# A change to a kernel

A Trainium2 kernel in raw Bass. Each change is traced through the code before it is run; then its result is given, and at the end why.

## The inputs

From the reference program:

~~~python
D_MODEL = 1024
BATCH = 1
SEQ = 512
DEPTH = 2
GRID_W = 64
CTX_LEN = 256
N_MIXERS = 2
D_FF = 4 * D_MODEL
N_MOD = 6
NORM_EPS = 1e-6
MLA_HEADS = 8
MLA_NOPE = 128
MLA_ROPE = 64
MLA_V = 128
MLA_Q_RANK = 384
MLA_KV_RANK = 256
ROPE_BASE = 10000.0
Q_BLOCK = 128
GLA_HEADS = 4
GLA_DK = D_MODEL // 2 // GLA_HEADS
GLA_DV = D_MODEL // GLA_HEADS
GLA_GATE_RANK = 16
GLA_TAU = 16.0
GLA_CHUNK = 64
N_MIXERS_2 = 4
DN_ALPHA = (2.0 * DEPTH) ** 0.25
DN_BETA = (8.0 * DEPTH) ** -0.25
LN_EPS = 1e-5
GDN_HEADS = 8
GDN_DK = D_MODEL // GDN_HEADS
GDN_DV = D_MODEL // GDN_HEADS
GDN_CONV = 4
GDN_CHUNK = 64
RET_HEADS = 4
RET_DK = D_MODEL // RET_HEADS
RET_DV = 2 * D_MODEL // RET_HEADS
RET_CHUNK = 128
RET_ROPE_BASE = 10000.0
GMLP_CHUNK = 128
GMLP_WIDTH = 2 * D_MODEL
GMLP_GROUPS = 8
SB_HEADS = 16
SB_DH = D_MODEL // SB_HEADS
SB_BLOCK = 128
FFN_HIDDEN = ((8 * D_MODEL // 3 + 255) // 256) * 256
FFN_CONV = 3
F32 = jnp.float32
_drawn_inputs = setup_inputs
def setup_inputs(seed=0):
    out = dict(first_inputs(seed))
    for name, value in second_inputs(seed + 1).items():
        if name != "x":
            out[name + "_2"] = value
    return out
def setup_inputs(seed=0):
    import zlib
    import numpy as np
    out = dict(_drawn_inputs(seed))
    spreads = {}
    factors = {'mla_g_q': 8.0,
     'mla_g_kv': 5.35,
     'gla_b_gate': 3.069,
     'gla_g_o': 51.139,
     'cond_b_2': 34.928,
     'ada_b_2': 4.539,
     'ffn_conv_b_2': 8.0,
     'gdn_norm_w_2': 21.352}
    for name, (base, spread) in spreads.items():
        noise = np.random.default_rng([zlib.crc32(name.encode()), seed]).standard_normal(out[name].shape)
        drawn = base * np.exp(spread * noise) if base else spread * noise
        out[name] = jnp.asarray(drawn.astype(out[name].dtype))
    for name, factor in factors.items():
        out[name] = (out[name] * factor).astype(out[name].dtype)
    return out
~~~

## The kernel

This version passes the check below. Parts that the changes do not touch are left out, as marked.

~~~python
import numpy as np
import concourse.bass as bass
from concourse import mybir
from contextlib import ExitStack
ACT = mybir.ActivationFunctionType
ALU = mybir.AluOpType
F32 = mybir.dt.float32
F32R = mybir.dt.float32r
U32 = mybir.dt.uint32
XY = mybir.AxisListType.XY
P = 128
D = 1024
DB = D // P
CTX, SEQ = 256, 512
T = CTX + SEQ
# ... lines 16 to 20 left out
MLA_H, NOPE, ROPE, Q_RANK, KV_RANK = 8, 128, 64, 384, 256
# ... lines 22 to 64 left out
MOD_SLOTS, MOD_Q = 4, 2
MOD_K = DB // MOD_Q
MOD_CHUNKS = 6 * DB
MOD_IT, MOD_UNIT = MOD_CHUNKS // 4, MOD_CHUNKS // 8
# ... lines 69 to 79 left out
class Steps:
    def __init__(self, eng, sem):
        self.eng, self.sem, self.n, self.it, self.per, self.local = eng, sem, 0, None, 0, 0
    def did(self, ins):
        ins.then_inc(self.sem, 1)
        if self.it is None:
            self.n += 1
        else:
            self.local += 1
    def settle(self):
        v = self.n if self.it is None else self.it * self.per + (self.n + self.local)
        self.eng.wait_ge(self.sem, v)
    def enter(self, it, per):
        self.it, self.per, self.local = it, per, 0
    def leave(self, iterations):
        assert self.local == self.per, (self.local, self.per)
        self.n, self.it = self.n + iterations * self.per, None
def first_and_second_block(nc, A, out):
    ctx = ExitStack()
    with ctx:
        def sb(name, shape, dt=F32):
            return ctx.enter_context(nc.sbuf_tensor(name, shape, dt))
        def sem(name):
            return ctx.enter_context(nc.semaphore(name))
        xT = sb("xT", [P, DB, T])
        base_tab = sb("base_tab", [P, 2 * P])
        ident, ones = base_tab[:, 0:P], base_tab[:, P:2 * P]
        tab = sb("tab", [P, 2048])
        cols = sb("cols", [P, VEC_TILES, P])
# ... lines 109 to 114 stand in the diff
        gate1 = sb("gate1", [P, DB, 2, GATE_RANK])
        gate2 = sb("gate2", [GATE_RANK, 2, P])
        w_ab = sb("w_ab", [P, DB, 16])
        a_dt = sb("a_dt", [GDN_H, 3])
        d_row = sb("d_row", [GDN_H, 2, SEQ])
        d_col = sb("d_col", [P, 5, LT, GDN_H])
        with ExitStack() as plain:
            def first(name, shape):
                return plain.enter_context(nc.sbuf_tensor(name, shape, F32))
            hT = first("hT", [P, DB, T])
            arena = first("arena", [P, FFB * T])
            wring = [first(f"wring{s}", [P, 4096]) for s in range(2)]
        x_lo = sb("x_lo", [P, DB, T], F32R)
        hid_hi, hid_lo = sb("hid_hi", [P, DB, T], F32R), sb("hid_lo", [P, DB, T], F32R)
        x_hi = sb("x_hi", [P, DB, T], F32R)
        sb("others", [P, DB, T])
        w_lo, w_hi = [None, None], [None, None]
        for s in range(2):
            w_lo[s], w_hi[s] = sb(f"w_lo{s}", [P, 2048], F32R), sb(f"w_hi{s}", [P, 2048], F32R)
# ... lines 134 to 151 left out
        y_mlp = carve(DB, T)
        relu = sq
# ... lines 154 to 156 left out
        gpad = carve(2, SEQ + 2)
# ... lines 158 to 231 left out
        mod_w = [a.rearrange("p (k n) -> p k n", k=MOD_K)
                 for a in (tab[:, 0:512], tab[:, 512:1024], tab[:, 1024:1536], rstd[:, 0:512])]
        mod_acc = tab[:, 1536:2048].rearrange("p (s v n) -> p s v n", s=2, v=2)
# ... lines 235 to 243 left out
        tab_in, rtab_in = sem("tab_in"), sem("rtab_in")
        gate2_in = sem("gate2_in")
        out_done = sem("out_done")
        w_loaded = [sem(f"w_loaded{s}") for s in range(2)]
# ... lines 248 to 254 stand in the diff
        dve_step, act_step = sem("dve_step"), sem("act_step")
        vec_turned, cols_ready = sem("vec_turned"), sem("cols_ready")
        x_turned, x_moved = sem("x_turned"), sem("x_moved")
        c_ready, e_ready = sem("c_ready"), sem("e_ready")
        ada_done, mod_ready = sem("ada_done"), sem("mod_ready")
# ... lines 260 to 262 left out
        x_ready = sem("x_ready")
        n_sq, n_used = sem("n_sq"), sem("n_used")
        n_std = sem("n_std")
        n_mul, h_ready = sem("n_mul"), sem("h_ready")
# ... lines 267 to 270 left out
        relu_free = sem("relu_free")
# ... lines 272 to 281 left out
        f_conv, f_silu = sem("f_conv"), sem("f_silu")
# ... lines 283 to 317 left out
        def vec(name, i, n):
            t, r, _ = VEC[name]
            return cols[:, t, r + i:r + i + n]
# ... lines 321 to 325 left out
        def piece(phase, it, i, by=1):
# ... lines 327 to 344 left out
        def _(sp):
            def slot_free(stage, it, j):
                g = GROUP0[stage] + j
                if g >= 2:
                    sp.wait_ge(w_used, g + it * GROUPS[stage])
                return g % 2
            def load(stage, it, j, src, k, n):
                s = slot_free(stage, it, j)
                dst = wring[s][:, 0:k * n].rearrange("p (k n) -> p k n", k=k)
                sp.dma_start(dst, src).then_inc(w_loaded[s], 16)
# ... lines 355 to 359 left out
            def in_columns(stage, w, n, k):
# ... lines 361 to 365 left out
                with sp.Fori(0, its) as it:
                    for j in range(2):
                        load(stage, it, j, wv[:, :, bass.ds(it * (2 * n) + j * n, n)], k, n)
            def mod_pieces(phase, it, i):
                for q in range(MOD_Q):
                    s = mod_slot(i, q)
                    sp.wait_ge(mod_used[s], piece(phase, it, i))
                    sp.dma_start(mod_w[s], aw[phase + 1][:, MOD_K * q:MOD_K * (q + 1), bass.ds(
# ... lines 374 to 386 stand in the diff
            def down(stage, w, k, phase=None):
                wv = blocks(w)
                if phase is not None:
                    sp.wait_ge(n_mul, 40)
                with sp.Fori(0, 4) as it:
                    for j in range(2):
                        load(stage, it, j, wv[:, :, bass.ds(it * (2 * P) + j * P, P)], k, P)
                        for i in range(j * MOD_UNIT, (j + 1) * MOD_UNIT if phase is not None else 0):
                            mod_pieces(phase, it, i)
# ... lines 396 to 399 left out
            with sp.Fori(0, MLA_H // 2) as it:
# ... lines 401 to 410 left out
            with sp.Fori(0, GLA_H) as it:
                sp.wait_ge(acc_ready, UNIT0["gla_head"] - UNITS["gla_head"] + 2 + it * UNITS["gla_head"])
                sp.dma_start(gate2[:, :, :], w2[:, :, bass.ds(it * P, P)]).then_inc(gate2_in, 16)
# ... lines 414 to 418 left out
            sp.wait_ge(g_done, GLA_H + 1)
# ... lines 420 to 432 left out
            def ffn(i):
                up = blocks(A["ffn_up_2"][i])
# ... lines 435 to 437 left out
                if i == 0:
                    sp.wait_ge(d_done, GDN_H // 2 + 1)
# ... lines 440 to 451 left out
            for t in range(LT):
                sp.wait_ge(o_moved, t + 1)
                sp.dma_start(out[0, t * P:(t + 1) * P, :], o_tok[:, t, :]).then_inc(out_done, 16)
            sp.wait_ge(out_done, 16 * LT)
        @block.tensor
        def _(pe):
# ... lines 458 to 468 left out
            def block_ready(k, after):
                if after is not None:
                    pe.wait_ge(h_ready, after + k + 1)
# ... lines 472 to 525 left out
            def mod_sum(phase, it, i, nv):
                pe.wait_ge(mod_used[mod_slot(i, MOD_Q - 1)], piece(phase, it, i) + 1)
# ... lines 528 to 633 left out
            def out_proj(stage, x, n, nk, per):
                for j in range(8):
# ... lines 636 to 638 left out
                    linear(unit(stage, j), w, (j % per) * P, x, n, nk).then_inc(acc_ready, 1)
# ... lines 640 to 653 left out
            def mlp(i, n):
# ... lines 655 to 659 left out
                with pe.Fori(0, 4) as it:
                    for u in range(16):
# ... lines 662 to 664 left out
                        for k in range(DB):
                            if u == 0:
                                input_split(k, DB * i)
                            if u == 8:
                                pe.wait_ge(relu_free, it * DB + (4 * DB * i + k + 3))
# ... lines 670 to 676 left out
            pe.wait_ge(mod_ready, 2)
# ... lines 678 to 894 left out
            def ffn(i):
                up = f"ffn{i}_up"
# ... lines 897 to 976 left out
            pe.wait_ge(x_ready, 64)
            for t in range(LT):
                if t >= 2:
                    pe.wait_ge(o_moved, t - 1)
                for b in range(DB):
                    last = pe.transpose(flat(sc[:, t % 2])[:, b * P:(b + 1) * P],
                                        xT[:, b, CTX + t * P:CTX + (t + 1) * P], ident)
                last.then_inc(o_turned, 1)
        @block.scalar
        def _(act):
            st = Steps(act, act_step)
            f = act.activation
            def squares(name, src, n, ready=None):
                _, b0, nb = NORMS[name]
                for b in range(nb):
                    if ready is not None:
# ... lines 993 to 996 left out
            def deviation(name, n, width, e=0):
                k, b0, nb = NORMS[name]
                act.wait_ge(n_used, b0 + nb)
                i, o = (sc[:, 0, :, 0:HALF], halves(rstd)) if n == T else (sc[:, 0, 0, 0:n], rstd[:, 0:n])
                st.did(f(o, i, ACT.Ln, scale=1.0 / width, bias=eps[:, e:e + 1]))
                st.settle()
                f(o, o, ACT.Exp, scale=-0.5).then_inc(n_std, 1)
            def high_input(n, b, h0):
                act.wait_ge(h_ready, h0 + b + 1)
                f(x_hi[:, b, 0:n], hT[:, b, T - n:T], ACT.Copy).then_inc(x_high, 1)
            def affine(l, q, n, mul0, split=False):
                for b in range(DB):
                    act.wait_ge(n_mul, mul0 + b + 1)
                    if n == T:
                        f(hT[:, b, 0:CTX], hT[:, b, 0:CTX], ACT.Identity, scale=dcol[:, l, q, b, 1:2],
                          bias=mod[:, l, 24 * (q // 2) + b, 1:2])
                    f(hT[:, b, CTX:T], hT[:, b, CTX:T], ACT.Identity, scale=dcol[:, l, q, b, 0:1],
# ... lines 1014 to 1026 stand in the diff
                    f(xT[:, b, CTX:T], xT[:, b, CTX:T], ACT.Identity, scale=col("ln_g_2", (2 * l + i) * DB + b),
                      bias=col("ln_b_2", (2 * l + i) * DB + b)).then_inc(x_ready, 1)
            def x_at(b0, seq=False):
                return lambda b: act.wait_ge(x_ready, b0 + b + 1)
            def y_at(stage):
# ... lines 1032 to 1047 left out
            f(cs[:, :, 0], vec("c", 0, DB), ACT.Silu)
            f(cs[:, :, 1], vec("c_ctx", 0, DB), ACT.Silu).then_inc(c_ready, 1)
            for b in range(DB):
                act.wait_ge(x_turned, b + 1)
                f(xT[:, b, :], flat(sc[:, b % 2])[:, 0:T], ACT.Copy).then_inc(x_moved, 1)
            act.wait_ge(relu_free, 2)
            act.wait_ge(x_moved, DB)
            squares("h0", lambda b: xT[:, b, :], T)
            deviation("h0", T, D)
            act.wait_ge(mod_ready, 1)
# ... lines 1058 to 1063 left out
            scale = (NOPE + ROPE) ** -0.5
            with act.Fori(0, MLA_H // 2) as it:
                for n in range(2 * QT):
                    act.wait_ge(p_max, it * 12 + n + 1)
                    if n % QT < 2:
                        i, o = sc[:, n % 2, 0, 0:CTX], prob[:, n % 2, 0:CTX]
                    else:
                        i, o = sc[:, n % 2, :, 0:HALF], halves(prob[:, n % 2, :])
                    f(o, i, ACT.Exp, bias=small[:, n % 2, 1:2], scale=scale,
                      accum_out=small[:, n % 2, 2:3]).then_inc(p_exp, 1)
            def high_weights(stage, it, j):
                s = loaded(act, stage, it, j)
                f(w_hi[s][:, :], wring[s][:, 0:2048], ACT.Copy).then_inc(w_high, 1)
            def mlp(i, n):
                S = f"mlp{i}"
                def quarter(it, final):
                    for u in range(16):
                        if u % 2 == 0 and u < 14:
                            high_weights(S, it, u // 2 + 1)
                        elif u == 14 and not final:
                            high_weights(S, it + 1, 0)
                        if u < 8:
                            finished(act, S, it, u)
                            act.wait_ge(relu_free, it * 8 + (32 * i + u + 1))
                            r = relu[:, u % 2, 0:n]
                            if n == T:
                                free(f(halves(r), unit(S, u)[:, :, 0:HALF], ACT.Relu), S, u)
                            else:
# ... lines 1092 to 1097 stand in the diff
            emptied(act, "mla_pair", MLA_H // 2 - 1, 33)
            for k in range(DB):
                last = f(cs[:, k, 2:3], cs[:, k, 2:3], ACT.Silu, bias=col("cond_b", k))
            last.then_inc(e_ready, 1)
            y_all = lambda b: hT[:, b, :]
            y_seq = lambda b: hT[:, b, CTX:T]
            x_all = lambda b: xT[:, b, :]
# ... lines 1105 to 1114 stand in the diff
            act.wait_ge(mod_summed, 2 + MOD_CHUNKS)
            deviation("y0m", T, D)
            const(tab[:, 0:1024], A["tab_gla"], tab_in)
            squares("h1", x_all, T, x_at(8))
            deviation("h1", T, D)
            act.wait_ge(mod_ready, 3)
            affine(1, 0, T, 16)
            S = "gla_head"
            with act.Fori(0, GLA_H) as it:
                st.enter(it, 5)
                for d in range(2):
                    emptied(act, S, it, d)
                    st.did(f(g_l, g_z[:, d, :], ACT.Abs))
                    st.settle()
                    st.did(f(g_l, g_l, ACT.Exp, scale=-1.0))
                    st.settle()
                    f(g_l, g_l, ACT.Ln, bias=1.0).then_inc(gl_ready, 1)
                    finished(act, S, it, 2 + d)
                    if d == 0:
                        free(f(g_q, unit(S, 2)[:, 0, :], ACT.Copy, scale=P ** -0.5), S, 2)
                    else:
                        free(f(halves(g_k), unit(S, 3)[:, :, 0:HALF], ACT.Copy), S, 3)
                    act.wait_ge(gG_ready, it * 2 + d + 1)
                    f(g_qt[:, d, :], g_G[:, CTX:T], ACT.Exp, scale=1 / 16)
                    f(g_kt[:, d, :], g_G[:, CTX:T], ACT.Exp, scale=-1 / 16)
                    f(g_ke[:, d, :], g_z[:, d, :], ACT.Exp, scale=1 / 16)
                    f(g_et[:, d, :], g_tot[:, d, :], ACT.Exp, scale=1 / 16).then_inc(gE_ready, 1)
                for d in range(2):
                    finished(act, S, it, 7 + d)
                    free(f(g_kEt[:, d, :], flat(unit(S, 7 + d))[:, 0:5 * P], ACT.Copy), S, 7 + d)
# ... lines 1145 to 1150 left out
                act.wait_ge(gss_ready, it * 1 + 1)
                st.did(f(rstd[:, 0:SEQ], sc[:, 1, 0, :], ACT.Ln, scale=1.0 / GLA_DV, bias=eps[:, 0:1]))
                st.settle()
                f(rstd[:, 0:SEQ], rstd[:, 0:SEQ], ACT.Exp, scale=-0.5).then_inc(gdev_ready, 1)
# ... lines 1155 to 1163 stand in the diff
            act.wait_ge(mod_summed, 2 + 2 * MOD_CHUNKS)
            deviation("y1m", SEQ, D)
            const(tab[:, 0:1664], A["tab_gdn"], tab_in)
            act.wait_ge(mod_ready, 4)
            modulate(2, 0, 24)
# ... lines 1169 to 1173 left out
            st.did(f(sq[0:GDN_H, 0, 0:SEQ], rstd[0:GDN_H, 0:SEQ], ACT.Abs))
            st.settle()
            st.did(f(sq[0:GDN_H, 0, 0:SEQ], sq[0:GDN_H, 0, 0:SEQ], ACT.Exp, scale=-1.0))
            st.settle()
            f(sq[0:GDN_H, 0, 0:SEQ], sq[0:GDN_H, 0, 0:SEQ], ACT.Ln, bias=1.0).then_inc(d_ga, 1)
# ... lines 1179 to 1183 left out
            with act.Fori(0, GDN_H // 2) as it:
                for j in range(3):
                    act.wait_ge(d_conv, it * 3 + max(2, j + 1))
                    if j < 2:
                        act.wait_ge(qk_ready, it * 2 + j + 1)
                        f(d_cp[:, j, :, 3:SEQ + 3], sc[:, j], ACT.Copy).then_inc(qk_moved, 1)
                    else:
                        finished(act, S, it, 0)
                        free(f(d_cp[:, 0, :, 3:SEQ + 3], unit(S, 0), ACT.Copy), S, 0)
# ... lines 1193 to 1196 left out
                for r, (x, y) in enumerate(((d_q, d_Y), (d_k, d_U))):
# ... lines 1198 to 1206 left out
                    free(f(y, unit(S, 4 + 2 * r), ACT.Ln, bias=eps[:, 0:1]), S, 4 + 2 * r)
                    emptied(act, S, it, 4 + 2 * r)
                    f(y, y, ACT.Exp, scale=-0.5).then_inc(d_len, 1)
# ... lines 1210 to 1215 left out
                for l in range(7):
                    finished(act, S, it, 11 + 3 * l)
                    free(f(d_Y, unit(S, 11 + 3 * l), ACT.Copy), S, 11 + 3 * l)
                for c in range(LT):
                    t, j = slice(c * P, (c + 1) * P), 31 + 4 * c
                    finished(act, S, it, j + 1)
                    free(f(d_vn, unit(S, j + 1)[:, :, 0:P], ACT.Copy), S, j + 1)
                    finished(act, S, it, j + 2)
                    free(f(d_o[:, :, t], unit(S, j + 2)[:, :, 0:P], ACT.Copy), S, j + 2)
                emptied(act, S, it, 45)
                f(sq[:, :, 0:SEQ], d_o, ACT.Square).then_inc(d_sq, 1)
                finished(act, S, it, 47)
# ... lines 1228 to 1237 stand in the diff
                    high_weights(up, it, 1)
                    finished(act, up, it, 0)
                    act.wait_ge(f_conv, it * 1 + (HIDB // 2 * i + i + 1))
                    free(f(gpad[:, :, 2:SEQ + 2], unit(up, 0), ACT.Copy), up, 0)
                    act.wait_ge(f_conv, it * 1 + (HIDB // 2 * i + i + 2))
                    f(gsilu, gconv, ACT.Silu).then_inc(f_silu, 1)
                    if not final:
                        high_weights(up, it + 1, 0)
# ... lines 1246 to 1259 stand in the diff
                free(f(r_raw[:, 0], unit(S, 0), ACT.Copy), S, 0)
                finished(act, S, it, 1)
                free(f(r_raw[:, 1], unit(S, 1), ACT.Copy, scale=1 / 16), S, 1)
                act.wait_ge(r_done, it * 1 + 1)
# ... lines 1264 to 1269 left out
                    else:
                        emptied(act, S, it, 10)
                    f(r_sqr[:, b, :], r_o[:, b, :], ACT.Square).then_inc(r_sq, 1)
                finished(act, S, it, 11)
# ... lines 1274 to 1284 stand in the diff
            tt, ts, stt, cp = dve.tensor_tensor, dve.tensor_scalar, dve.scalar_tensor_tensor, dve.tensor_copy
            MUL, ADD, SUB, MIN, MAX = ALU.mult, ALU.add, ALU.subtract, ALU.min, ALU.max
# ... lines 1287 to 1296 stand in the diff
                    st.did(tt(y[:, b], y[:, b], rstd[:, 0:n], MUL))
                st.settle()
                for b in range(DB):
                    if n == T:
                        stt(xT[:, b, 0:CTX], y[:, b, 0:CTX], dcol[:, l, q, b, 1:2], xT[:, b, 0:CTX], MUL, ADD)
                    stt(xT[:, b, CTX:T], y[:, b, n - SEQ:n], dcol[:, l, q, b, 0:1], xT[:, b, CTX:T],
                        MUL, ADD).then_inc(x_ready, 1)
            dve.memset(eps[:, 0:1], 1e-6).then_inc(relu_free, 1)
            dve.memset(eps[:, 1:2], 1e-5 / ALPHA ** 2).then_inc(relu_free, 1)
            dve.wait_ge(vec_turned, 1)
            for t in range(VEC_TILES):
                n = vec_rows[t]
                last = cp(cols[:, t, 0:n], flat(acc[:, 0])[:, t * P:t * P + n])
            last.then_inc(cols_ready, 1)
            dve.wait_ge(cols_ready, 1)
            def modulation(l, i0, i1, nv, src=None):
                if src is None:
                    src = mod_psum[:, MOD_AT:MOD_AT + 48 * nv].rearrange("p (i v) -> p i v", v=nv)
                o = src[:, i0 * DB:i1 * DB]
                for v in range(nv):
                    b = vec("ada_b" if l < 2 else "ada_b_2", 48 * (l % 2) + i0 * DB, (i1 - i0) * DB)
                    st.did(tt(mod[:, l, i0 * DB:i1 * DB, v], o[:, :, v], b, ADD))
                st.settle()
                for q, (m, plus) in enumerate(((1, 1.0), (2, 0.0), (4, 1.0), (5, 0.0))):
                    if not i0 <= m < i1:
                        continue
                    for v in range(nv):
                        src = mod[:, l, m * DB:(m + 1) * DB, v]
                        if l < 2:
                            last = stt(dcol[:, l, q, :, v], src, plus, vec("norm_g", (4 * l + q) * DB, DB), ADD, MUL)
# ... lines 1327 to 1332 stand in the diff
                    s = mod_slot(i, q)
                    dve.wait_ge(mod_loaded[s], piece(phase, it, i, 16))
                    for kk in range(MOD_K):
                        for j, v in enumerate(vs):
                            k = MOD_K * q + kk
                            a, w = mod_acc[:, i % 2, j, :], mod_w[s][:, kk, :]
                            if k == 0:
                                ins = ts(a, w, cs[:, k, v:v + 1], None, MUL)
                            else:
                                ins = stt(a, w, cs[:, k, v:v + 1], a, MUL, ADD)
                        if kk == MOD_K - 1:
                            ins.then_inc(mod_used[s], 1)
                            dve.wait_ge(mod_used[s], piece(phase, it, i) + 1)
                        else:
                            st.did(ins)
                            st.settle()
            normed("h0", T)
# ... lines 1350 to 1353 left out
            for j in range(5):
                finished(dve, "mla_in", 0, j)
                free(cp(halves(cq[:, j, :] if j < 3 else ckv[:, j - 3, :]), unit("mla_in", j)[:, :, 0:HALF]), "mla_in", j)
            finished(dve, "mla_in", 0, 5)
            free(cp(halves(kraw[0:64]), unit("mla_in", 5)[0:64, :, 0:HALF]), "mla_in", 5)
            finished(dve, "mla_rope", 0, 0)
            free(cp(halves(qraw), unit("mla_rope", 0)[:, :, 0:HALF]), "mla_rope", 0)
# ... lines 1361 to 1371 left out
            for name, x, nb, g in (("cq", cq, 3, "mla_g_q"), ("ckv", ckv, 2, "mla_g_kv")):
                deviation_of(name)
                for b in range(nb):
                    stt(x[:, b, :], x[:, b, :], col(g, b), rstd[:, :], MUL, MUL).then_inc(lat_ready, 1)
            S = "mla_pair"
            scale = (NOPE + ROPE) ** -0.5
            with dve.Fori(0, MLA_H // 2) as it:
# ... lines 1379 to 1395 left out
                tt(qr[:, CTX:T], qr[:, CTX:T], ktmp, ADD).then_inc(qrope_ready, 1)
                for n in range(2 * QT + 1):
                    e, t, s = n // QT, n % QT, n % 2
                    if n < 2 * QT:
# ... lines 1400 to 1403 left out
                        ts(small[:, s, 1:2], small[:, s, 0:1], -scale, None, MUL).then_inc(p_max, 1)
# ... lines 1405 to 1409 left out
                    if n < 2 * QT:
# ... lines 1411 to 1413 left out
                        st.settle()
                        ts(prob[:, s, 0:w], prob[:, s, 0:w], small[:, s, 3:4], None, MUL).then_inc(p_ready, 1)
                    if n:
                        m, u = n - 1, 11 + 2 * (n - 1)
                        finished(dve, S, it, u)
                        if m < 8:
                            cp(mod[:, 0, bass.ds(it * 8 + (2 * DB + m), 1), :], unit(S, u)[:, 1:2, 0:2])
                        elif m < 10:
                            cp(cs[:, bass.ds(it * 2 + (m - 8), 1), 2:3], unit(S, u)[:, 1:2, 0:1])
                        free(cp(attn[:, bass.ds(it * 2 + m // QT, 1), (m % QT) * P:(m % QT) * P + P],
# ... lines 1424 to 1426 left out
            modulation(0, 2, 6, 2, mod[:, 0])
            dve.wait_ge(mod_ready, 2)
            for s in range(MOD_SLOTS):
                dve.memset(mod_w[s % 3][:, s // 3, 0:1], 0.0).then_inc(mod_used[s], 1)
            for s in range(2):
                dve.memset(mod_acc[:, s, 0, 0:1], 0.0).then_inc(mod_summed, 1)
            def out_y(stage, n):
                for j in range(8):
                    finished(dve, stage, 0, j)
                    if n == T:
                        ins = cp(halves(hT[:, j, :]), unit(stage, j)[:, :, 0:HALF])
                    else:
                        ins = cp(hT[:, j, CTX:T], unit(stage, j)[:, 0, :])
                    free(ins, stage, j)
            def split_weights(stage, it, j):
                s = (GROUP0[stage] + j) % 2
                dve.wait_ge(w_high, SPLIT0[stage] + j + 1 + it * GROUPS[stage])
                tt(w_lo[s][:, :], wring[s][:, 0:2048], w_hi[s][:, :].bitcast(F32), SUB).then_inc(w_split, 1)
# ... lines 1445 to 1459 stand in the diff
                        if u % 2 == 0 and u < 14:
                            split_weights(S, it, u // 2 + 1)
# ... lines 1462 to 1472 stand in the diff
                                y = halves(y_mlp[:, u - 8, :])
                                ins = tt(y, y, unit(S, u)[:, :, 0:HALF], ADD)
                            else:
                                y = y_mlp[:, u - 8, 0:n]
                                ins = tt(y, y, unit(S, u)[:, 0, 0:n], ADD)
# ... lines 1478 to 1484 stand in the diff
                st.leave(3)
                quarter(3, True)
                dve.wait_ge(mod_summed, 2 + MOD_CHUNKS * (i + 1))
                modulation(i + 1, 0, 6, 2 - i)
# ... lines 1489 to 1495 stand in the diff
            for d in range(2):
                finished(dve, "gla_gate", 0, d)
                free(cp(halves(hgate[0:GATE_RANK, d, :]), unit("gla_gate", d)[0:GATE_RANK, :, 0:HALF]), "gla_gate", d)
            dve.memset(g_AT[:, :, :], 0.0).then_inc(g_done, 1)
# ... lines 1500 to 1503 left out
            with dve.Fori(0, GLA_H) as it:
                st.enter(it, 18)
                dve.wait_ge(g_done, it * 1 + 1)
                for d in range(2):
                    finished(dve, S, it, d)
                    free(ts(halves(g_z[:, d, :]), unit(S, d)[:, :, 0:HALF], dyncol("gla_b_gate", it * 1 + 4 * d), None, ADD), S, d)
                for d in range(2):
                    emptied(dve, S, it, d)
                    dve.wait_ge(gl_ready, it * 2 + d + 1)
                    st.did(stt(g_g, g_z[:, d, :], 0.0, g_l, MIN, SUB))
                    st.settle()
                    if d == 1:
                        dve.wait_ge(gE_ready, it * 2 + 1)
                    st.did(dve.tensor_tensor_scan(g_G, keep64, g_g, 0.0, MUL, ADD))
                    st.settle()
                    st.did(cp(g_tot[:, d, :], c64(g_G)[:, :, 63]))
                    if d == 1:
                        st.did(tt(g_g, g_G, g_g, SUB))
                        st.settle()
                        st.did(tt(c64(g_G), g_tot[:, 1, :].unsqueeze(2).to_broadcast([P, 12, 64]), c64(g_g), SUB))
                    st.settle()
                    tt(c64(g_z[:, d, :]), g_tot[:, d, :].unsqueeze(2).to_broadcast([P, 12, 64]), c64(g_G), SUB).then_inc(gG_ready, 1)
# ... lines 1526 to 1551 left out
                for d in range(2):
                    for i, t in enumerate(order[d]):
# ... lines 1554 to 1556 left out
                        if i == 0:
                            ins = cp(g_S[:, d, 0, :], p)
                        else:
                            ins = stt(g_S[:, d, i, :], g_S[:, d, i - 1, :], g_dec[:, d, t:t + 1], p, MUL, ADD)
# ... lines 1561 to 1565 left out
                        else:
                            st.did(ins)
# ... lines 1568 to 1570 left out
                            st.settle()
                for b in range(2):
                    finished(dve, S, it, 14 + b)
                    free(cp(g_o[:, b, :], unit(S, 14 + b)[:, 0, :]), S, 14 + b)
                dve.wait_ge(gdev_ready, it * 1 + 1)
                for b in range(2):
                    st.did(stt(g_o[:, b, :], g_o[:, b, :], col("gla_g_o", b), rstd[:, 0:SEQ], MUL, MUL))
                st.settle()
                tt(g_out[:, bass.ds(it * 2, 2), :], g_o, g_r, MUL).then_inc(g_done, 1)
# ... lines 1580 to 1586 stand in the diff
            dve.wait_ge(d_ga, 1)
            free(ts(rstd[0:GDN_H, 0:SEQ], unit("gdn_gate", 0)[0:GDN_H, 0, :], a_dt[:, 1:2], None, ADD), "gdn_gate", 0)
            dve.wait_ge(d_ga, 2)
            st.did(stt(rstd[0:GDN_H, 0:SEQ], rstd[0:GDN_H, 0:SEQ], 0.0, sq[0:GDN_H, 0, 0:SEQ], MAX, ADD))
            st.settle()
            st.did(ts(rstd[0:GDN_H, 0:SEQ], rstd[0:GDN_H, 0:SEQ], a_dt[:, 2:3], -1.0, MUL, MUL))
            st.settle()
            dve.wait_ge(tab_in, 48)
            dve.tensor_tensor_scan(d_row[:, 1, :], keep128[0:GDN_H, :], rstd[0:GDN_H, 0:SEQ], 0.0, MUL, ADD).then_inc(d_rows, 1)
# ... lines 1596 to 1598 left out
            cp(d_col[:, 0:2].rearrange("p r c h -> p (r c h)"), sc[:, 1, 0, 0:64]).then_inc(d_gc, 1)
# ... lines 1600 to 1602 left out
            cp(d_col[:, 4], gl)
            tt(d_col[:, 3], gl, d_col[:, 1], SUB).then_inc(d_glr, 1)
            dve.wait_ge(d_ga, 3)
            st.did(ts(d_col[:, 2], d_col[:, 2], -1.0, None, MUL))
            st.settle()
# ... lines 1608 to 1614 left out
            with dve.Fori(0, GDN_H // 2) as it:
# ... lines 1616 to 1661 left out
                cp(chunks(d_U), c8(ident)).then_inc(d_init, 1)
# ... lines 1663 to 1678 left out
                for l in range(7):
# ... lines 1680 to 1685 left out
                    free(tt(d_U, d_U, unit(S, k), SUB), S, k)
# ... lines 1687 to 1695 left out
                for c in range(LT):
                    t, j = slice(c * P, (c + 1) * P), 31 + 4 * c
                    finished(dve, S, it, j)
                    for e in range(2):
                        ins = stt(d_r[:, e, :], unit(S, j)[:, e, 0:P], colh(2, c, it, e), d_V[:, e, t], MUL, ADD)
                        if e:
                            free(ins, S, j)
                        else:
                            st.did(ins)
                    emptied(dve, S, it, j)
                    st.settle()
# ... lines 1707 to 1710 left out
                    for e in range(2):
                        ins = stt(d_S[:, e, :], d_S[:, e, :], colh(4, c, it, e), unit(S, j + 3)[:, e, 0:P], MUL, ADD)
                    free(ins, S, j + 3)
                    emptied(dve, S, it, j + 3)
                dve.wait_ge(d_len, it * 3 + 3)
                st.did(stt(d_o, d_o, col("gdn_norm_w", 0), d_Y, MUL, MUL))
# ... lines 1717 to 1723 stand in the diff
                        free(stt(xT[:, j, CTX:T], unit(stage, j)[:, 0, :], dcol[:, l, q, j, 0:1], xT[:, j, CTX:T], MUL, ADD), stage, j)
                    return
                with dve.Fori(0, 4) as it:
                    st.enter(it, MOD_IT * MOD_Q * (MOD_K - 1) if phase else 0)
                    for j in range(2):
                        if phase:
                            for c in range(j * MOD_UNIT, (j + 1) * MOD_UNIT):
                                mod_chunk(phase, it, c, (2,))
                        finished(dve, stage, it, j)
                        x = xT[:, bass.ds(it * 2 + j, 1), CTX:T]
                        free(stt(x, unit(stage, j)[:, 0:1, :], dcol[:, l, q, bass.ds(it * 2 + j, 1), 0], x, MUL, ADD), stage, j)
                st.leave(4)
                if phase:
# ... lines 1737 to 1754 stand in the diff
                    for tap in (2, 0, 1):
                        for b in range(2):
                            w = dyncol(f"conv_w{i}", it * 2 + (HIDB * tap + b))
                            s = gpad[:, b, tap:tap + SEQ]
                            if tap == 2:
                                ins = ts(gconv[:, b, :], s, w, dyncol("conv_b", it * 2 + (HIDB * i + b)), MUL, ADD)
                            else:
                                ins = stt(gconv[:, b, :], s, w, gconv[:, b, :], MUL, ADD)
                            if tap != 1:
                                st.did(ins)
                        if tap != 1:
                            st.settle()
                    ins.then_inc(f_conv, 1)
                    if not last:
                        split_weights(up, it + 1, 0)
                    dve.wait_ge(f_silu, it * 1 + (HIDB // 2 * i + 1))
                    finished(dve, up, it, 1)
                    free(tt(hid2[:, bass.ds(it * 2, 2), :], gsilu, unit(up, 1), MUL), up, 1)
                with dve.Fori(0, HIDB // 2 - 1) as it:
                    st.enter(it, 2 * 2)
# ... lines 1775 to 1784 stand in the diff
            tcos, tsin = r_tab[:, 0, :], r_tab[:, 1, :]
            S = "ret_head"
            with dve.Fori(0, RET_H) as it:
                st.enter(it, 9)
                for i in range(2):
# ... lines 1790 to 1792 left out
                    st.did(tt(r_tmp[:, 0, :], b, tsin, MUL))
                    st.did(tt(r_tmp[:, 1, :], b, tcos, MUL))
                    st.did(tt(oa, a, tcos, MUL))
                    st.did(tt(ob, a, tsin, MUL))
                    st.settle()
                    tt(oa, oa, r_tmp[:, 0, :], SUB)
                    tt(ob, ob, r_tmp[:, 1, :], ADD).then_inc(r_rotd, 1)
                    dve.wait_ge(r_rotd, it * 2 + i + 1)
                for j in range(2):
                    finished(dve, S, it, 2 + j)
                    free(cp(r_v[:, 2 * j:2 * j + 2, :], unit(S, 2 + j)), S, 2 + j)
# ... lines 1804 to 1811 left out
                for j in range(2):
                    finished(dve, S, it, 8 + j)
                    free(cp(r_o[:, 2 * j:2 * j + 2, :], unit(S, 8 + j)), S, 8 + j)
# ... lines 1815 to 1817 left out
                for b in range(4):
                    ins = stt(r_o[:, b, :], unit(S, 10)[:, 0, :], -1.0 / RET_DV, r_o[:, b, :], MUL, ADD)
                    if b < 3:
                        ins.then_inc(r_cent, 1)
                    else:
                        free(ins, S, 10)
                dve.wait_ge(r_dev, it * 1 + 1)
                st.did(tt(r_o, r_o, rstd[:, 0:SEQ].unsqueeze(1).to_broadcast([P, 4, SEQ]), MUL))
# ... lines 1826 to 1835 stand in the diff
                cp(o_tok[:, t, :], flat(sc[:, t % 2])).then_inc(o_moved, 1)
def tables():
    f = np.float32
    eye = np.eye(P, dtype=f)
# ... lines 1840 to 1876 left out
def kernel(**inputs):
# ... lines 1878 to 1885 left out
    for name, a in given.items():
        arrays[f"in_{name}"] = a
        A[name] = nc.dram_tensor(f"in_{name}", a.shape, _mybir.dt.from_np(a.dtype), kind="ExternalInput").ap()
# ... lines 1889 to 1892 left out
~~~

## The check

Each version is built for the chip and then run in the instruction-level simulator with its race detector on. The run must end, and the outputs must be finite and agree with the reference within bounds. A version can fail by a data race, a semaphore race, a deadlock, NaN or inf, wrong values, a read of memory that it has not written, or a refusal by the build. The simulator fills memory that was never written with NaN and refuses most reads of bytes that still belong to an earlier tile.

## Change 1, to the kernel above

~~~diff
--- before.py
+++ after.py
@@ -109,6 +109,7 @@
         cs = sb("cs", [P, DB, 3])
         mod = sb("mod", [P, 4, 48, 2])
         dcol = sb("dcol", [P, 4, 4, DB, 2])
+        ln_col = sb("ln_col", [P, 3, 2, DB])
         eps = sb("eps", [P, 2])
         sq = sb("sq", [P, 2, T])
         rstd = sb("rstd", [P, T])
@@ -248,7 +249,8 @@
         w_high = sem("w_high")
         w_split = sem("w_split")
         x_high, x_split = sem("x_high"), sem("x_split")
-        hid_square = sem("hid_square")
+        hid_square, hid_high = sem("hid_square"), sem("hid_high")
+        ln_cols = sem("ln_cols")
         w_used = sem("w_used")
         acc_ready = sem("acc_ready")
         acc_free = [sem(f"acc_free{s}") for s in range(2)]
@@ -374,13 +376,14 @@
                         it * (MOD_IT * P) + i * P, P)]).then_inc(mod_loaded[s], 16)
             def mlp(i):
                 w1, w2 = blocks(A["mlp_w1"][i]), blocks(A["mlp_w2"][i])
-                sp.wait_ge(n_mul, 16 + 16 * i)
                 with sp.Fori(0, 4) as it:
                     for g in range(8):
                         if g < 4:
                             load(f"mlp{i}", it, g, w1[:, :, bass.ds(it * D + g * 256, 256)], DB, 256)
                         else:
                             load(f"mlp{i}", it, g, w2[:, bass.ds(it * DB, DB), (g - 4) * 256:(g - 3) * 256], DB, 256)
+                        if g == 1:
+                            sp.wait_ge(n_mul, 16 + 16 * i)
                         for u in range(2 * g - 2, 2 * g if g < 7 else 2 * g + 1):
                             if u in MOD_AFTER:
                                 mod_pieces(i, it, MOD_AFTER[u])
@@ -1014,13 +1017,18 @@
                       bias=mod[:, l, 24 * (q // 2) + b, 0:1]).then_inc(h_ready, 1)
                     if split:
                         high_input(n, b, mul0)
-            def modulate(l, q, x0, split=False):
+            def modulate(l, q, x0):
                 for b in range(DB):
                     act.wait_ge(x_ready, x0 + b + 1)
                     f(hT[:, b, CTX:T], xT[:, b, CTX:T], ACT.Identity, scale=dcol[:, l, q, b, 0:1],
                       bias=mod[:, l, 24 * (q // 2) + b, 0:1]).then_inc(h_ready, 1)
+            def modulate_normed(i, mul0, h0, split):
+                for b in range(DB):
+                    act.wait_ge(n_mul, mul0 + b + 1)
+                    f(hT[:, b, CTX:T], xT[:, b, CTX:T], ACT.Identity, scale=ln_col[:, i, 0, b:b + 1],
+                      bias=ln_col[:, i, 1, b:b + 1]).then_inc(h_ready, 1)
                     if split:
-                        high_input(SEQ, b, x0 + DB)
+                        high_input(SEQ, b, h0)
             def layer_norm_out(l, i, mul0):
                 for b in range(DB):
                     act.wait_ge(n_mul, mul0 + b + 1)
@@ -1092,6 +1100,8 @@
                                 free(f(r, unit(S, u)[:, 0, 0:n], ACT.Relu), S, u)
                             emptied(act, S, it, u)
                             f(r, r, ACT.Square).then_inc(hid_square, 1)
+                            act.wait_ge(hid_square, it * 8 + (32 * i + u + 1))
+                            f(hid_hi[:, u, 0:n], r, ACT.Copy).then_inc(hid_high, 1)
                 with act.Fori(0, 3) as it:
                     quarter(it, False)
                 quarter(3, True)
@@ -1105,10 +1115,10 @@
             x_seq = lambda b: xT[:, b, CTX:T]
             squares("y0", y_all, T, y_at("mla_out"))
             deviation("y0", T, D)
+            high_weights("mlp0", 0, 0)
             squares("h0m", x_all, T, x_at(0))
             deviation("h0m", T, D)
             act.wait_ge(mod_ready, 2)
-            high_weights("mlp0", 0, 0)
             affine(0, 2, T, 8, True)
             mlp(0, T)
             squares("y0m", lambda b: y_mlp[:, b, :], T, lambda b: emptied(act, "mlp0", 3, 8 + b))
@@ -1155,9 +1165,9 @@
             st.leave(GLA_H)
             squares("y1", y_seq, SEQ, y_at("gla_out"))
             deviation("y1", SEQ, D)
+            high_weights("mlp1", 0, 0)
             squares("h1m", x_seq, SEQ, x_at(16))
             deviation("h1m", SEQ, D)
-            high_weights("mlp1", 0, 0)
             affine(1, 2, SEQ, 24, True)
             mlp(1, SEQ)
             squares("y1m", lambda b: y_mlp[:, b, 0:SEQ], SEQ, lambda b: emptied(act, "mlp1", 3, 8 + b))
@@ -1228,10 +1238,9 @@
                 free(f(d_Y, unit(S, 47), ACT.Ln, scale=1.0 / P, bias=eps[:, 0:1]), S, 47)
                 emptied(act, S, it, 47)
                 f(d_Y, d_Y, ACT.Exp, scale=-0.5).then_inc(d_len, 1)
-            def layer_norm(stage, name, l, i, x0, mul0):
+            def layer_norm(name, x0):
                 squares(name, x_seq, SEQ, lambda b: act.wait_ge(n_cent, x0 - 32 + b + 1))
                 deviation(name, SEQ, D, 1)
-                layer_norm_out(l, i, mul0)
             def ffn(i):
                 up = f"ffn{i}_up"
                 def pair(it, final):
@@ -1246,14 +1255,17 @@
                 with act.Fori(0, HIDB // 2 - 1) as it:
                     pair(it, False)
                 pair(HIDB // 2 - 1, True)
-            layer_norm("gdn_out", "ln0", 0, 0, 32, 32)
             high_weights("ffn0_up", 0, 0)
-            modulate(2, 2, 32, True)
+            layer_norm("ln0", 32)
+            act.wait_ge(ln_cols, 1)
+            modulate_normed(0, 32, 40, True)
+            layer_norm_out(0, 0, 32)
             ffn(0)
-            layer_norm("ffn0_down", "ln0f", 0, 1, 40, 40)
+            layer_norm("ln0f", 40)
             const(r_tab[:, :, :], A["tab_ret"].rearrange("p (a n) -> p a n", a=6), rtab_in)
-            act.wait_ge(mod_ready, 5)
-            modulate(3, 0, 40)
+            act.wait_ge(ln_cols, 2)
+            modulate_normed(1, 40, 48, False)
+            layer_norm_out(0, 1, 40)
             S = "ret_head"
             with act.Fori(0, RET_H) as it:
                 finished(act, S, it, 0)
@@ -1274,11 +1286,13 @@
                 free(f(rstd[:, 0:SEQ], unit(S, 11)[:, 0, :], ACT.Ln, scale=1.0 / RET_DV, bias=eps[:, 0:1]), S, 11)
                 emptied(act, S, it, 11)
                 f(rstd[:, 0:SEQ], rstd[:, 0:SEQ], ACT.Exp, scale=-0.5).then_inc(r_dev, 1)
-            layer_norm("ret_out", "ln1", 1, 0, 48, 48)
             high_weights("ffn1_up", 0, 0)
-            modulate(3, 2, 48, True)
+            layer_norm("ln1", 48)
+            modulate_normed(2, 48, 56, True)
+            layer_norm_out(1, 0, 48)
             ffn(1)
-            layer_norm("ffn1_down", "ln1f", 1, 1, 56, 56)
+            layer_norm("ln1f", 56)
+            layer_norm_out(1, 1, 56)
         @block.vector
         def _(dve):
             st = Steps(dve, dve_step)
@@ -1287,10 +1301,17 @@
             def deviation_of(name):
                 k, _, _ = NORMS[name]
                 dve.wait_ge(n_std, k + 1)
-            def normed(name, n):
+            def over_deviation(out, n, x0=None):
+                for b in range(DB):
+                    tt(out[:, b, T - n:T], xT[:, b, T - n:T], rstd[:, 0:n], MUL).then_inc(n_mul, 1)
+                    if x0 is not None and b >= 2:
+                        low_input(n, b - 2, x0)
+                if x0 is not None:
+                    low_input(n, DB - 2, x0)
+                    low_input(n, DB - 1, x0)
+            def normed(name, n, x0=None):
                 deviation_of(name)
-                for b in range(DB):
-                    tt(hT[:, b, T - n:T], xT[:, b, T - n:T], rstd[:, 0:n], MUL).then_inc(n_mul, 1)
+                over_deviation(hT, n, x0)
             def residual(name, n, l, q, y):
                 deviation_of(name)
                 for b in range(DB):
@@ -1327,6 +1348,17 @@
                         else:
                             last = ts(dcol[:, l, q, :, v], src, 1.0, 1.0 if plus else 1.0 / ALPHA, ADD, MUL)
                 last.then_inc(mod_ready, 1)
+                norms = {2: [(0, 2)], 3: [(1, 0), (2, 2)]}.get(l, [])
+                for i, q in norms:
+                    dve.wait_ge(mod_ready, l + 2)
+                    g, b = (vec(name, i * DB, DB) for name in ("ln_g_2", "ln_b_2"))
+                    st.did(tt(ln_col[:, i, 0, :], g, dcol[:, l, q, :, 0], MUL))
+                    st.did(tt(ln_col[:, i, 1, :], b, dcol[:, l, q, :, 0], MUL))
+                    st.settle()
+                    st.did(tt(ln_col[:, i, 1, :], ln_col[:, i, 1, :], mod[:, l, 12 * q:12 * q + DB, 0], ADD))
+                    st.settle()
+                if norms:
+                    dve.memset(mod_acc[:, 0, 0, 0:1], 0.0).then_inc(ln_cols, 1)
             def mod_chunk(phase, it, i, vs):
                 dve.wait_ge(mod_summed, MOD_CHUNKS * phase + i + 1 + it * MOD_IT)
                 for q in range(MOD_Q):
@@ -1445,15 +1477,8 @@
             def low_input(n, b, x0):
                 dve.wait_ge(x_high, x0 + b + 1)
                 tt(x_lo[:, b, T - n:T], hT[:, b, T - n:T], x_hi[:, b, 0:n].bitcast(F32), SUB).then_inc(x_split, 1)
-            def split_input(n, x0):
-                for b in range(DB):
-                    low_input(n, b, x0)
             def mlp(i, n):
                 S = f"mlp{i}"
-                split_weights(S, 0, 0)
-                split_input(n, DB * i)
-                st.did(dve.memset(y_mlp[:, :, 0:n], 0.0))
-                st.settle()
                 dve.wait_ge(e_ready, 1)
                 def quarter(it, last):
                     for u in range(16):
@@ -1462,11 +1487,9 @@
                         elif u == 14 and not last:
                             split_weights(S, it + 1, 0)
                         if u < 8:
-                            dve.wait_ge(hid_square, it * 8 + (32 * i + u + 1))
-                            h, hi, lo = relu[:, u % 2, 0:n], hid_hi[:, u, 0:n], hid_lo[:, u, 0:n]
-                            st.did(cp(hi, h))
-                            st.settle()
-                            tt(lo, h, hi.bitcast(F32), SUB).then_inc(relu_free, 1)
+                            dve.wait_ge(hid_high, it * 8 + (32 * i + u + 1))
+                            tt(hid_lo[:, u, 0:n], relu[:, u % 2, 0:n], hid_hi[:, u, 0:n].bitcast(F32),
+                               SUB).then_inc(relu_free, 1)
                         else:
                             finished(dve, S, it, u)
                             if n == T:
@@ -1478,7 +1501,7 @@
                             free(ins, S, u)
                         if u in MOD_AFTER:
                             mod_chunk(i, it, MOD_AFTER[u], ((0, 1), (2,))[i])
-                per = 8 + MOD_IT * MOD_Q * (MOD_K - 1)
+                per = MOD_IT * MOD_Q * (MOD_K - 1)
                 with dve.Fori(0, 3) as it:
                     st.enter(it, per)
                     quarter(it, False)
@@ -1489,7 +1512,9 @@
                 dve.wait_ge(mod_ready, 3 + i)
             out_y("mla_out", T)
             residual("y0", T, 0, 1, hT)
-            normed("h0m", T)
+            dve.memset(y_mlp[:, :, :], 0.0)
+            split_weights("mlp0", 0, 0)
+            normed("h0m", T, 0)
             mlp(0, T)
             residual("y0m", T, 0, 3, y_mlp)
             normed("h1", T)
@@ -1580,7 +1605,9 @@
             st.leave(GLA_H)
             out_y("gla_out", SEQ)
             residual("y1", SEQ, 1, 1, hT[:, :, CTX:T])
-            normed("h1m", SEQ)
+            dve.memset(y_mlp[:, :, 0:SEQ], 0.0)
+            split_weights("mlp1", 0, 0)
+            normed("h1m", SEQ, DB)
             mlp(1, SEQ)
             residual("y1m", SEQ, 1, 3, y_mlp[:, :, 0:SEQ])
             finished(dve, "gdn_gate", 0, 0)
@@ -1717,7 +1744,8 @@
                 st.settle()
                 tt(d_out[:, bass.ds(it * 2, 2), :], d_o, d_z, MUL).then_inc(d_done, 1)
             st.leave(GDN_H // 2)
-            def add_residual(stage, l, q, loop, phase=None):
+            def add_residual(stage, l, q, loop, x0, phase=None):
+                dve.wait_ge(x_ready, x0)
                 if not loop:
                     for j in range(8):
                         finished(dve, stage, 0, j)
@@ -1737,18 +1765,14 @@
                     dve.wait_ge(mod_summed, 2 + MOD_CHUNKS * (phase + 1))
                     modulation(phase + 1, 0, 6, 1)
                     dve.wait_ge(mod_ready, 3 + phase)
-            def layer_norm(name, i):
+            def layer_norm(name, i, x0=None):
                 dve.wait_ge(n_mean, i + 1)
                 for b in range(DB):
                     stt(xT[:, b, CTX:T], sc[:, 0, 1, :], -1.0 / D, xT[:, b, CTX:T], MUL, ADD).then_inc(n_cent, 1)
                 deviation_of(name)
-                for b in range(DB):
-                    tt(xT[:, b, CTX:T], xT[:, b, CTX:T], rstd[:, 0:SEQ], MUL).then_inc(n_mul, 1)
+                over_deviation(xT, SEQ, x0)
             def ffn(i):
                 up = f"ffn{i}_up"
-                split_weights(up, 0, 0)
-                dve.memset(gpad[:, :, 0:2], 0.0).then_inc(f_conv, 1)
-                split_input(SEQ, DB * (2 + i))
                 def pair(it, last):
                     split_weights(up, it, 1)
                     emptied(dve, up, it, 0)
@@ -1775,10 +1799,12 @@
                     pair(it, False)
                 st.leave(HIDB // 2 - 1)
                 pair(HIDB // 2 - 1, True)
-            add_residual("gdn_out", 2, 1, False)
-            layer_norm("ln0", 0)
+            add_residual("gdn_out", 2, 1, False, 32)
+            split_weights("ffn0_up", 0, 0)
+            dve.memset(gpad[:, :, 0:2], 0.0).then_inc(f_conv, 1)
+            layer_norm("ln0", 0, DB * 2)
             ffn(0)
-            add_residual("ffn0_down", 2, 3, True, 2)
+            add_residual("ffn0_down", 2, 3, True, 40, 2)
             layer_norm("ln0f", 1)
             dve.memset(gpad[:, :, 0:2], 0.0).then_inc(r_done, 1)
             dve.wait_ge(rtab_in, 16)
@@ -1826,10 +1852,12 @@
                 st.settle()
                 tt(r_out[:, bass.ds(it * 4, 4), :], r_o, r_gate, MUL).then_inc(r_done, 1)
             st.leave(RET_H)
-            add_residual("ret_out", 3, 1, False)
-            layer_norm("ln1", 2)
+            add_residual("ret_out", 3, 1, False, 48)
+            split_weights("ffn1_up", 0, 0)
+            dve.memset(gpad[:, :, 0:2], 0.0).then_inc(f_conv, 1)
+            layer_norm("ln1", 2, DB * 3)
             ffn(1)
-            add_residual("ffn1_down", 3, 3, True)
+            add_residual("ffn1_down", 3, 3, True, 56)
             layer_norm("ln1f", 3)
             for t in range(LT):
                 dve.wait_ge(o_turned, t + 1)
~~~

### Trace

1. The hunks, in order.
- New SBUF tensor `ln_col` [P,3,2,DB], 192 bytes per partition.
- New semaphores `hid_high`, `ln_cols`.
- SP `mlp`: the wait `n_mul >= 16+16i` moves from before the loop to after the load of `g == 1`.
- ACT: `modulate` loses `split`; new `modulate_normed` reads `xT`, `ln_col`, writes `hT`, raises `h_ready`.
- ACT `mlp`: a new wait on `hid_square`, a Copy into `hid_hi`, raises `hid_high`.
- `high_weights("mlp0"/"mlp1",0,0)` move ahead of `squares("h0m"/"h1m")`.
- ACT `layer_norm` loses `layer_norm_out`, now called after `modulate_normed`; `high_weights("ffn*_up",0,0)` move ahead; `ln_cols` waits 1 and 2.
- DVE `over_deviation` interleaves `low_input` with the `n_mul` multiplies.
- DVE `modulation` fills `ln_col` for l = 2, 3 and raises `ln_cols` on a memset of `mod_acc[:,0,0,0:1]`.
- DVE `mlp` loses its head (`split_weights`, `split_input`, the settled `y_mlp` memset) and the `hi` copy; `per` drops by 8.
- The `y_mlp` memsets and `split_weights` move before `normed("h0m"/"h1m")`.
- `add_residual` gains the wait `x_ready >= x0`; DVE `ffn` head moves before `layer_norm`.

2. `ln_col` values. The old path gave h = (xn·g+b)·dcol+mod; the new one uses scale g·dcol and bias b·dcol+mod, which is the same product. Pairs: i=0 is (l=2,q=2), i=1 is (3,0), i=2 is (3,2), matching the old `modulate(2,2)`, `(3,0)`, `(3,2)`. The gain rows i·DB match `(2*l+i)*DB` = 0, 8, 16. `12*q` equals `24*(q//2)` for q = 0, 2. The arithmetic agrees.

3. Is `ln_col` written before it is read? For l=2, `mod_ready >= 4` is met by this call's `last` increment (ACT waits 4 before `modulate(2,0,24)`); for l=3 it is 5. Both sums end in `st.settle()`, then the memset raises `ln_cols` to 1 and 2. ACT waits 1 before i=0 and 2 before i=1; i=2 follows wait 2 in ACT's program. The `st.did` calls fall after `st.leave`, so the loop counts are untouched. The memset on `mod_acc` (tab[:,1536]) comes after `mod_summed >= 2+2*MOD_CHUNKS` and before `x_ready` from `residual("y1m")`; lines for the `tab_gdn` load helper `const` are left out. That load is issued by ACT after `deviation("y1m")`, whose squares wait on emptied mlp1 units, not on `ln_cols`.

4. Follow that. `const(tab[:,0:1664], A["tab_gdn"], tab_in)` covers column 1536, and `mod_acc[:,0,0,0:1]` is tab[:,1536:1537]. On DVE the order after mlp1's last quarter is: `wait mod_summed >= 2+48*2 = 98`, `modulation(2,0,6,1)`, the new memset of tab[:,1536], `wait mod_ready >= 4`, `residual("y1m")`. On ACT: `squares("y1m")` gated by `emptied(act,"mlp1",3,8+b)`, `wait mod_summed >= 98`, `deviation("y1m")` (waits `n_used`, settles its Ln, issues Exp), then the table load, and only afterwards `act.wait_ge(mod_ready, 4)`. `emptied` is met by DVE's `free(ins, S, u)` in the last quarter, which precedes `modulation`. `n_used` comes from TensorE's sums of ACT's squares, which need nothing from DVE's `modulation`. So no wait ahead of the load depends on the memset, and DVE does not wait on `tab_in` until `dve.wait_ge(tab_in, 48)`, after `residual("y1m")`. The memset and the load both write tab[:,1536] with no order between them. In the old code ACT's `mod_summed` wait closed the last accesses of `mod_acc`; the memset is a new access after that point. If it lands second, it writes 0 into one table column.

5. The l=3 memset, in `add_residual("ffn0_down")`, follows `mod_summed >= 2+48*3`. ACT's next load goes to `r_tab`, whose placement is left out.

6. SP wait move. `mod_pieces` indices: g=0 gives u in (-2,-1), g=1 gives (0,1) after the wait, so `mod_w[3]` (in `rstd`) is still loaded after `n_mul >= 16`. Deadlock question: DVE needs `w_high` for group 0 before `normed`, ACT needs `w_loaded`; loads g=0,1 are now issued before the wait, g=0 gated by `w_used` from earlier TensorE stages. The cycle is broken by that move.

7. `over_deviation` with x0: `low_input(b-2)` waits `x_high >= x0+b-1`, raised by ACT after `n_mul >= mul0+b-1`, already issued. For h0m, b=2: DVE has raised n_mul to 11; ACT needs 9 for block 0, then `h_ready >= 9`, raises x_high to 1. ACT also needs `mod_ready >= 2`, raised before `out_y`. The tail handles blocks 6, 7. For ln0: x0=16, `h_ready` base 40 (24+8 for modulate 2,0 gives 32..40), ln0f gives 48..56, ln1 base 56; x_high bases 16 and 24 match. No circular wait.

8. `hid_hi` on ACT. Index `it*8+32i+u+1` is the same for `hid_square` and `hid_high`: 1 at it=0,u=0; 32 at it=3,u=7; 33 for i=1. ACT's self-wait covers the Square. TensorE's earlier reads of `hid_hi` (units 8..15 of the previous quarter) precede unit u's matmuls, and the Trainium skill, PSUM page, states matmuls complete in program order; `finished(act,S,it,u)` covers them. `relu_free` from DVE follows `hid_high`, so TensorE's wait at u==8 covers both halves. `per` loses the eight `st.did(cp)`. ACT already writes F32R into `x_hi`.

9. The `y_mlp` memset has no semaphore, but later DVE steps in `split_weights` and `low_input` follow, and the first add follows `st.settle()` only if `mod_chunk` runs at u<8; `MOD_AFTER` is left out. `n_mul` increments from later DVE instructions return through `x_high`. `y_mlp` is taken to be carved at the arena base over buffers TensorE read in `mla_out`; `out_y` waited `finished` on all eight units, which closes that.

10. `modulate_normed` reads `xT[:,b]` and `layer_norm_out` then overwrites it on ACT. For split=True `high_input` waits `h_ready` for each b. For ln0f (split=False) there is no such wait between the read of block 7 and its overwrite eight instructions later; ScalarE's queue is strict FIFO, and this is a write after a read, met later than step 4 in any case. DVE's new `x_ready` waits 32, 40, 48, 56 order `add_residual` after `layer_norm_out`. The `gpad` memset follows `finished` on all `gdn_out` units.

11. Weighing. Counts, values and waits close in steps 2, 3, 6, 7, 8. The first open fault is step 4: the l=2 memset of tab[:,1536] against the `tab_gdn` load into tab[:,0:1664], unordered on every schedule since `act.wait_ge(mod_ready, 4)` comes after the load and is raised before the memset anyway. The race detector should report the pair first.

Verdict before the run: it fails with a data race (chance of passing: 10 in 100).

### Result

The version failed with a data race.

~~~text
RaceCondition: Single-core race (core 0)
WRITE(tab) without proper synchronization with prior op WRITE(tab) which is DVE instruction #2109, but this WRITE is only synchronized with DVE instructions through #2100. The current op is SDMA packets on HWDGE queue of Activation (qActDynamicHW) engines 0,1,2,3,4,5,6,7,8,9,10,11,12,13,14,15 (#28 on engine 0).
Prior Instruction I-10429 : DVE Memset wait:S[dve_step]>=783 out=[dt.float32@tab_set+1536:[[2048, 128], [1, 1]]] mode=Const constant=0  update:S[ln_cols]++1
Current Instruction I-7071 : ACT DMACopy out=[dt.float32@tab_set:[[2048, 128], [1, 1664]]] in=[dt.float32@in_tab_gdn_set:[[1664, 128], [1, 1664]]] queue=qActDynamicHW mode=Copy oob_is_err=True cce_op=AluOpType.bypass single_packet=False ant_dge_precooked=True  update:S[tab_in]+=16
~~~

## Trying a fix

Step 4 found it: I-10429 is the `mod_acc` memset on tab column 1536 that raises `ln_cols`, and I-7071 is the `tab_gdn` load into columns 0 to 1663. The repair lets the last addition into `ln_col` raise `ln_cols`, which also removes the l=3 memset.

~~~diff
--- before.py
+++ after.py
@@ -1356,8 +1356,9 @@
                     st.did(tt(ln_col[:, i, 1, :], b, dcol[:, l, q, :, 0], MUL))
                     st.settle()
-                    st.did(tt(ln_col[:, i, 1, :], ln_col[:, i, 1, :], mod[:, l, 12 * q:12 * q + DB, 0], ADD))
-                    st.settle()
-                if norms:
-                    dve.memset(mod_acc[:, 0, 0, 0:1], 0.0).then_inc(ln_cols, 1)
+                    ins = tt(ln_col[:, i, 1, :], ln_col[:, i, 1, :], mod[:, l, 12 * q:12 * q + DB, 0], ADD)
+                    if i == norms[-1][0]:
+                        ins.then_inc(ln_cols, 1)
+                    else:
+                        st.did(ins)
             def mod_chunk(phase, it, i, vs):
                 dve.wait_ge(mod_summed, MOD_CHUNKS * phase + i + 1 + it * MOD_IT)
~~~

No write to `tab` is left after the table load may start. `ln_cols` still reaches 1 and 2; for l=3 the settle of pair 2 covers the addition of pair 1. The calls lie outside the counted loops, so `per` holds. The remaining risk is later: the unsettled `xT` rewrite after `modulate_normed(1)`, and the `r_tab` load, which no longer follows the `n_mul` waits. Chance of passing: 77 in 100.

The patched version passed the check.

The run confirms that the last addition can carry `ln_cols`: the fault is cured, and the increment still follows the `ln_col` writes. The pass does not isolate the other hunks, and the patched version was not run on a chip. Nothing of the change is given up, and the l=3 memset is gone too; whether it was a fault stays open, since the placement of `r_tab` is left out. The forecast's "No write to `tab` is left" is false: `mod_chunk` with phase 2 writes `mod_acc` after the load.

## Why change 1 failed

Two writes to the same bytes, one by an engine and one by another engine's DMA, need a wait that orders them; the message reports such a pair.

In the passing kernel the load was protected by `act.wait_ge(mod_summed, 2 + 2 * MOD_CHUNKS)`, that is 98, a count that includes the two older `mod_acc` memsets. The new memset came after that count.

The Trainium skill, "Trainium Architecture — The Big Picture", calls unsynchronised access to the same memory a real hazard: on a chip a late memset would write 0 into that table column (not run; the column's contents are left out).

The trace in hindsight. Step 4 decided it. Step 10 is false on one count: the wait `x_ready >= 32` is met by DVE's own `residual("y1m")`, the fourth group of eight increments, and no `layer_norm_out` precedes it; only the waits 40, 48 and 56 order `add_residual` after `layer_norm_out`.

Steps 3 and 4 rested on left-out lines (`const`, `emptied`, the waits in `squares`, TensorE's `n_used`); the message confirms that none of them covers the memset. Step 9 guessed `y_mlp`'s place "at the arena base", wrongly, and lacked `MOD_AFTER`.

The patched version keeps both other doubts: the unsettled `y_mlp` memset of step 9 and the ln0f read-then-overwrite of `xT` on ACT in step 10. The detector accepts them; neither was tried on a chip.

To carry over. When a change adds a dummy write only to carry a semaphore increment, resolve its target to the underlying tensor and columns, and check that every conflicting access to those bytes by another engine or a DMA, a table load among them, is ordered before or after that write, directly or through a chain of waits.
